# Gated convolution and pooling block with split-float32, Winograd-style matrix products

A Trainium2 kernel in Tile, and a series of changes to it. Each change is traced through the code, then its result is given.

The kernel runs units of matrix steps: a P step multiplies two K tiles into the `PE` banks, and an S step forms seven Winograd-style products over the `PE` and shared `PF` banks. Scalar and Vector split each operand into a float32r high part and a remainder, and three of the four partial products are summed in PSUM. Weights arrive through three `raw` buffers and are split into blocks of `ring` ahead of use by `pump()`, in step order, while the current step multiplies. Epilogues wait in `queue` and are popped between matmul groups, with intermediate results kept in DRAM tiles. Tile tracks the accesses and orders the engines; `replace_by` reuses the SBUF bytes of closed pools.

## The inputs

The reference program's inputs, by name, type and shape:

~~~text
x: float32 [1, 256, 4096]
norm_w: float32 [1, 4096]
w_in: float32 [1, 4096, 20480]
pool_w: float32 [1, 4, 512, 512]
pool_scale: float32 [1, 2048]
conv_w: float32 [1, 3, 2048]
conv_b: float32 [1, 2048]
gate_b: float32 [1, 2, 4096]
w_branch: float32 [1, 2, 2048, 4096]
w_out: float32 [1, 4096, 4096]
final_norm_w: float32 [4096]
~~~

## The kernel

This version passes the check below. Parts that the changes do not touch are left out, as marked.

~~~python
from collections import deque
from contextlib import ExitStack
import concourse.bass as bass
import concourse.tile as tile
from concourse import mybir
from concourse.masks import make_identity
from concourse._compat import with_exitstack
F32 = mybir.dt.float32
F32R = mybir.dt.float32r
BF16 = mybir.dt.bfloat16
AF = mybir.ActivationFunctionType
ALU = mybir.AluOpType
P = 128
T = 256
D = 4096
HALF = D // 2
NU = 1024
NH = 512
EPS = 1e-6
WINDOWS = (2, 4, 8, 16)
KB = 256
NP_X, NS_X = 7, 9
NB = 2
NP_Y, NS_Y = (6, 5), (2, 3)
RING = 64
NRAW = 3
AHEAD = 3
TICK = 6
WARM, WARM_1, WARM_2 = 10, 8, 0
DIRECT_LAST = (1,)
PACE = 5
TAIL = 3
@with_exitstack
def hybrid_block(ctx: ExitStack, tc: tile.TileContext, x, x_t, norm_t, w_first, w_in, pool_w, pool_scale,
# ... lines 35 to 39 left out
    def act(dst, src, func=AF.Copy, **kw):
        return pin(nc.scalar.activation(dst, src, func, **kw))
    def tt(dst, a, b, op):
        return pin(nc.vector.tensor_tensor(out=dst, in0=a, in1=b, op=op))
    def mul(dst, a, b):
        return tt(dst, a, b, ALU.mult)
    def add(dst, a, b):
        return tt(dst, a, b, ALU.add)
    def sub(dst, a, b):
        return tt(dst, a, b, ALU.subtract)
    def stt(dst, a, s, b, op0, op1, **kw):
        return pin(nc.vector.scalar_tensor_tensor(out=dst, in0=a, scalar=s, in1=b, op0=op0, op1=op1, **kw))
    def load(dst, src):
        return pin(nc.sync.dma_start(dst, src))
    def move(dst, src):
        return pin(nc.gpsimd.dma_start(dst, src))
    def move_add(dst, src):
        return pin(nc.gpsimd.dma_start(dst, src, accum_op=ALU.add))
    const = ctx.enter_context(tc.tile_pool(name="const", bufs=1))
    PSUM = bass.MemoryType.PSUM
    psum = ctx.enter_context(tc.tile_pool(name="psum", bufs=1, space=PSUM))
    dram = ctx.enter_context(tc.tile_pool(name="dram", bufs=1, space=bass.MemoryType.DRAM))
    def sb(name, shape, dt=F32):
        return const.tile(shape, dt, name=name)
    arena = sb("arena", [P, (4 * NP_X + 7 * NS_X + 2 * NB) * KB], F32R)
    ring = sb("ring", [P, RING * KB], F32R)
    raw = sb("raw", [P, NRAW, 2 * NU])
    R = sb("R", [P, 2, NU])
    E = sb("E", [P, 2, NU])
    V = sb("V", [P, 2, NH])
# ... lines 70 to 73 left out
    par = sb("par", [P, 64])
    rin = sb("rin", [P, 2])
    rout = sb("rout", [P, 2])
    ossq = sb("ossq", [P, 2, 6])
    PE = [[psum.tile([P, NH], F32, name=f"sums{t}{n}") for n in range(2)] for t in range(2)]
    PF = [psum.tile([P, NH], F32, name=f"shared{i}") for i in range(4)]
    gates_d = dram.tile([2, 4, P, 2, NU], F32, name="gates_d")
    y_d = dram.tile([2, 2, P, 4, 2, T], F32, name="y_d")
    m_d = dram.tile([4, P, 4, 2, T], F32, name="m_d")
    z_d = dram.tile([2, P, 2, NU], F32, name="z_d")
    o_d = dram.tile([3, P, 2, NU], F32, name="o_d")
    lower, upper = {}, {}
    def close(place):
        if place:
            place["stack"].close()
            place.clear()
    def replace_by(name, place=upper):
        close(upper)
        close(place)
        place["stack"] = stack = ExitStack()
        ctx.enter_context(stack)
        return stack.enter_context(tc.tile_pool(name=name, bufs=1))
    Y = replace_by("y", lower).tile([P, 2, NU], F32, name="Y")
    xrows = xf.rearrange("(t p) d -> p t d", p=P)
    xhome = (R, E, Y, R)
    def xc(a, b=None):
        q = flat(xhome[a // 4])[:, a % 4 * 2 * T:((b or a + 1) - 1) % 4 * 2 * T + 2 * T]
        return q if b else q.rearrange("p (k c) -> p k c", k=2)
    def load_x(a, b, queue=None):
        pin((queue or nc.sync).dma_start(xc(a, b), x_t[:, a:b].rearrange("p q k c -> p (q k c)")))
    def flat(q):
        return q.rearrange("p o c -> p (o c)")
    op = replace_by("opening")
    sa = op.tile([P, 8, P], F32, name="sa")
    diag, ones, std = (op.tile([P, P], F32, name=n) for n in ("diag", "ones", "std"))
    rbc = op.tile([P, T], F32, name="rbc")
    warm = V[:, 0, 0:P].bitcast(BF16)
    def p_slot(i):
        return arena[:, 4 * KB * i:4 * KB * (i + 1)].rearrange("p (a k t c) -> p a k t c", a=2, k=2, t=2)
    def s_slot(i):
        n = 9 if i < NB else 7
        o = (4 * NP_X + 7 * i + 2 * min(i, NB)) * KB
        return arena[:, o:o + n * KB].rearrange("p (a o c) -> p a o c", a=2, o=n)
    def sp_slot(i):
        o = (4 * NP_X + 7 * i + 2 * min(i, NB)) * KB
        return arena[:, o:o + 4 * KB].rearrange("p (a k t c) -> p a k t c", a=2, k=2, t=2)
    Q3, Q5, Q6, Q7, A12, A22, A11, A21 = range(8)
    class Operand:
        def __init__(self, kind, view, region):
            self.kind, self.view, self.region = kind, view, region
            self.ready = False
        def block(self, part, i):
            return self.view[:, part, i]
    busy = {}
    class Ring:
        def __init__(self, size):
            self.size, self.head, self.live = size, 0, []
        def alloc(self, n):
            at = self.head if self.head + n <= self.size else 0
            for a, m, _, _ in self.live:
                if at < a + m and a < at + n:
                    return None
            if at == 0 and self.head + n > self.size and any(a >= self.head for a, *_ in self.live):
                return None
            block = [at, n, 0, n]
# ... lines 139 to 141 left out
        def release(self, block, n):
            block[2] += n
            while self.live and self.live[0][2]:
                first = self.live[0]
                first[0] += first[2]
# ... lines 147 to 152 left out
    held = []
    def settle():
        while held:
            held.pop(0)()
    def piece(block, off, n):
        o = (block[0] + off) * KB
        return ring[:, o:o + n * KB]
    class Step:
        def __init__(self, unit, kind, src=None, op=None, **kw):
            self.unit, self.kind, self.src, self.op = unit, kind, src, op
            self.__dict__.update(kw)
            self.raw = None
            self.ending = self.opening = False
            self.pre, self.post, self.first = [], [], []
        def micros(self):
            r = None if self.src is None else self.raw
            def half(n):
                def f(block):
                    self.blocks[n] = block
                    self.h[n] = piece(block, 0, 4).rearrange("p (k n) -> p k n", k=2)
                    self.l[n] = piece(block, 4, 4).rearrange("p (k n) -> p k n", k=2)
                    q = r.rearrange("p (k n) -> p k n", k=2)[:, :, n * NH:(n + 1) * NH]
                    if self is steps[0] and n == 0:
                        act(self.h[n][:, 0], q[:, 0])
                        x_direct(0)
                        for k in range(2):
                            if k:
                                act(self.h[n][:, k], q[:, k])
                            sub(self.l[n][:, k], q[:, k], self.h[n][:, k].bitcast(F32))
                        return
                    if self is steps[0]:
                        for k in range(2):
                            act(self.h[n][:, k], q[:, k])
                            sub(self.l[n][:, k], q[:, k], self.h[n][:, k].bitcast(F32))
                        return
                    act(self.h[n], q)
                    sub(self.l[n], q, self.h[n].bitcast(F32))
# ... lines 190 to 196 left out
                    def f(block):
                        self.blocks[n] = block
                        self.h[n] = piece(block, 0, 4).rearrange("p (k n) -> p k n", k=2)
                        self.l[n] = piece(block, 4, 4).rearrange("p (k n) -> p k n", k=2)
                        act(self.h[n], q[:, :, n * NH:(n + 1) * NH])
                    return f
                def low(n):
                    def f(_):
                        sub(self.l[n], q[:, :, n * NH:(n + 1) * NH], self.h[n].bitcast(F32))
                        settle()
                    return f
                return self.pre + [(8, None, high(0)), (0, None, low(0)), (8, None, high(1)), (0, None, low(1))] + self.post
            if self.kind == "S":
                q = r.rearrange("p (i n) -> p i n", i=4)
                tv = V
                def direct(block):
# ... lines 213 to 215 left out
                    act(self.dh, q[:, 1:4])
                def sums(_):
                    add(tv, q[:, 0:1].to_broadcast([P, 2, NH]), q[:, 1:3])
                    settle()
                    sub(self.dl, q[:, 1:4], self.dh.bitcast(F32))
                    add(q[:, 0], tv[:, 0], q[:, 2])
                def t13(block):
# ... lines 223 to 225 left out
                    act(self.h13, tv)
                    sub(self.l13, tv, self.h13.bitcast(F32))
                def place24(block):
                    self.b24 = block
                    t = piece(block, 0, 8).rearrange("p (i a n) -> p i a n", i=2, a=2)
                    self.h24, self.l24 = t[:, :, 0], t[:, :, 1]
                def t24(_):
                    add(q[:, 1], q[:, 0], q[:, 3])
                    act(self.h24, q[:, 0:2])
                    def low24():
                        sub(self.l24, q[:, 0:2], self.h24.bitcast(F32))
                        self.prepared = True
                    held.append(low24)
                return self.pre + self.post + [(12, None, direct), (0, None, sums), (8, None, t13), (8, None, place24),
                                               (0, lambda: head_of_next(self), t24)]
            if self.kind == "B":
                def parts(block):
                    self.block = block
                    self.h = piece(block, 0, 8).rearrange("p (t n) -> p t n", t=2)
                    self.l = piece(block, 8, 8).rearrange("p (t n) -> p t n", t=2)
                    act(self.h, R)
                    sub(self.l, R, self.h.bitcast(F32))
                    settle()
                return [(16, lambda: self.unit.flags.get("base"), parts)]
            if self.kind == "M":
                g = self.g
                e = E.rearrange("p a n -> p (a n)")[:, g * 1024:(g + 1) * 1024].rearrange(
                    "p (k t) -> p k t", k=4)
                def weights(block):
                    self.bw = block
                    self.h = piece(block, 0, 8).rearrange("p (k n) -> p k n", k=4)
                    self.l = piece(block, 8, 8).rearrange("p (k n) -> p k n", k=4)
                    q = r.rearrange("p (k n) -> p k n", k=4)
                    act(self.h, q)
                    sub(self.l, q, self.h.bitcast(F32))
                    settle()
                def pooled(block):
                    self.ba = block
                    self.ah = piece(block, 0, 4).rearrange("p (k t) -> p k t", k=4)
                    self.al = piece(block, 4, 4).rearrange("p (k t) -> p k t", k=4)
                    act(self.ah, e)
                    sub(self.al, e, self.ah.bitcast(F32))
                return [(16, None, weights), (8, lambda: self.unit.flags.get(f"pooled{g}"), pooled)]
        def groups(self):
            gs = []
            if self in steps[0:2]:
                for n in range(2):
                    order = ((0, 0), (1, 0), (0, 1), (1, 1), (2, 0), (2, 1)) if self is steps[0] and n == 0 else (
                        [(i, k) for i in range(3) for k in range(2)])
                    for i, k in order:
                        for t in range(2):
                            ah, al = self.op.standing(k, t)
                            h, l = self.h[n][:, k], self.l[n][:, k]
                            gs.append([("E", t, n), [((ah, h), (al, h), (ah, l))[i]], None])
                    gs[-1][2] = [(self.blocks[n], 8)]
            elif self.kind == "P":
                order = [(t, n) for n in self.halves for t in self.toks]
                if self.ending or self.opening:
                    order = [(t, n) for t in self.toks for n in self.halves]
                for t, n in order:
# ... lines 286 to 314 left out
    class Unit:
        def __init__(self, name, src, seq, ops, epi, scaled=False, before=None, dst=None):
            self.name, self.scaled, self.before, self.epi, self.dst = name, scaled, before, epi, dst or R
            self.flags = {}
            self.halves = False
            self.added = None
            self.steps = []
            for kind, i in seq:
                if kind in "PS":
                    self.steps.append(Step(self, kind, src(i), ops[i],
                                           toks=(0, 1), halves=(0, 1), final=True, closing=False))
                elif kind == "B":
                    self.steps.append(Step(self, "B", band=i))
                elif kind == "M":
                    self.steps.append(Step(self, "M", pw[i], g=i % 2))
            self.s = any(st.kind == "S" for st in self.steps)
            main = [st for st in self.steps if st.kind in "PS"]
            if main[-1].kind == "S":
                main[-1].closing = True
            self.total, self.seen = {}, {}
            for st in main:
                if st.kind == "P":
                    for t in range(2):
                        for n in range(2):
                            b = ("E", t, n)
                            self.total[b] = self.total.get(b, 0) + 6
                else:
                    for b in (("F", 0, 0), ("E", 0, 0), ("E", 0, 1), ("F", 0, 1), ("F", 1, 0), ("F", 1, 1),
                              ("E", 1, 1)):
                        self.total[b] = self.total.get(b, 0) + 3
        def closed(self, *banks):
            return all(self.seen.get(b, 0) == self.total.get(b, 0) for b in banks)
    SHARED = [("F", t, n) for t in range(2) for n in range(2)]
# ... lines 348 to 350 left out
    def shared(i):
        return PF[i]
    def evacuate(u, t, n):
        dst = E if u.s else u.dst
        kw = dict(scale=rin[:, t:t + 1]) if u.scaled else {}
        act(dst[:, t, n * NH:(n + 1) * NH], PE[t][n], **kw)
    def joins(u, early=True):
        u.flags["joined"] = True
        def q(t, n):
# ... lines 360 to 369 left out
    def halves(fn):
        return [lambda t=t: fn(t) for t in range(2)]
# ... lines 372 to 401 left out
            def f(j=j):
                for i in range(2):
                    for t in range(2):
                        c = (2 * j + i) * P
                        pin(nc.tensor.transpose(shared(j)[:, i * T + t * P:i * T + (t + 1) * P],
                                                src[:, t, c:c + P], ident))
                done(j)
            items.append(f)
        return items
    def pairs(items):
        return [lambda a=a, b=b: (a(), b()) for a, b in zip(items[::2], items[1::2])]
# ... lines 413 to 415 left out
    def chan(tile_):
        return tile_.rearrange("p a n -> p (a n)").rearrange("p (b t) -> p b t", t=T)
    def bankview(j):
        return shared(j).rearrange("p (b t) -> p b t", t=T)
    def gap(n):
        return [None] * n
    def sigmoid_mul():
# ... lines 423 to 450 left out
    def direct_at(i):
        return 7 if i < NP_X + NB else 0
    for i in range(NP_X, NP_X + NS_X):
        d = direct_at(i)
        x_ops[i].standing = standing_s(x_ops[i], ((d, d + 1), (A12, A22)))
    for i in range(NP_X, NP_X + NB):
        m_ops[i].standing = standing_s(m_ops[i], ((A11, 7), (A12, A22)))
    def sequence(np_, ns_):
        ps, ss = list(range(np_)), list(range(np_, np_ + ns_))
        seq = [("P", ps.pop(0)) for _ in range(np_ - max(ns_ - 1, 0) if ns_ else np_)]
        while ss:
            seq.append(("S", ss.pop(0)))
            if ps:
                seq.append(("P", ps.pop(0)))
        return seq
    def spread_sequence(ns_, first=1, last=1):
        n = NP_X + NS_X
        ps, ss = list(range(n - ns_)), list(range(n - ns_, n))
        at = {first + (2 * i + 1) * (n - first - last) // (2 * ns_) for i in range(ns_)}
        return [("S", ss.pop(0)) if i in at else ("P", ps.pop(0)) for i in range(n)]
    def at_places(at):
        n = NP_X + NS_X
        ps, ss = list(range(n - len(at))), list(range(n - len(at), n))
        return [("S", ss.pop(0)) if i in at else ("P", ps.pop(0)) for i in range(n)]
    few = NS_X - NB
    LAST_FIRST = ("cc0",)
    PLACES = {
        "cc0": (2, 4, 6, 8, 10, 13, 15),
        "cz0": (5, 7, 8, 10, 11, 13, 15),
        "cb0": (3, 5, 6, 8, 9, 11, 12, 14, 15),
        "cu1": (4, 5, 7, 9, 10, 12, 13, 14, 15),
        "cc1": (3, 5, 6, 8, 9, 11, 12, 14, 15),
        "cz1": (5, 7, 8, 10, 11, 13, 14, 15),
        "cb1": (3, 5, 6, 8, 9, 11, 12, 14, 15),
        "pz0": (5, 7, 8, 10, 11, 13, 14, 15),
        "pu0": (3, 5, 7, 8, 10, 11, 13, 15),
        "pz1": (3, 5, 6, 8, 9, 11, 12, 14, 15),
        "pu1": (4, 6, 7, 9, 10, 12, 13, 15),
        "g0_0": (3, 5, 6, 8, 9, 11, 12, 14, 15),
        "g1_3": (3, 5, 7, 9, 11, 13, 15),
    }
    GATE = (2, 4, 5, 7, 8, 10, 11, 13, 15)
    def late_sequence(ns_):
        n = NP_X + NS_X
        ps, ss = list(range(n - ns_)), list(range(n - ns_, n))
        seq = [("P", ps.pop(0)) for _ in range(n - 2 * ns_ + 1)]
        while ss:
            seq.append(("S", ss.pop(0)))
            if ps:
                seq.append(("P", ps.pop(0)))
        return seq
    seq_even = spread_sequence(NS_X)
    seq_late = late_sequence(few)
    seq_turned = spread_sequence(NS_X, 5)
    seq_0 = [("P", i) for i in range(NP_X + NS_X)]
    def by_letters(n, kinds):
        ps, ss = iter(range(NP_Y[n])), iter(range(NP_Y[n], ny))
        return [(k, next(ps if k == "P" else ss)) for k in kinds]
    seqs_y = [by_letters(0, "PPPPPSPS"), by_letters(1, "PPPSPSPS")]
    seq_yp = [("P", i) for i in range(ny)]
    def in_unit(name, col, epi, seq=None, **kw):
        def src(i):
            return win[col // NU, i]
        if seq is None:
            seq = at_places(PLACES[name])
            if name in LAST_FIRST:
                pairs_s = [i for k, i in seq if k == 'S']
                pairs_s = iter(pairs_s[1:] + pairs_s[:1])
                seq = [(k, next(pairs_s) if k == 'S' else i) for k, i in seq]
        units.append(Unit(name, src, seq, x_ops, epi, scaled=True, **kw))
        return units[-1]
    def conv_units(c, first=False):
        base = 2 * HALF + c * NU
        def c_epi(u):
# ... lines 525 to 539 left out
        def gate(j):
            y = chan(Y)[:, 2 * j:2 * j + 2]
            mul(y, bankview(j), y)
        def z_epi(u):
            return sigmoid_mul() + [lambda: move(z_d[c], R)]
        def b_epi(u):
            return [lambda: move(E, z_d[c])] + gap(6) + [lambda: mul(R, R, E)] + gap(4) + transposes(R, gate) + [
                lambda: put(y_d[1, c], chan(Y))]
        in_unit(f"cu{c}", base, lambda u: [], seq=seq_0 if first else None, dst=Y)
        in_unit(f"cc{c}", base + 2 * HALF, c_epi)
        in_unit(f"cz{c}", base + 3 * HALF, z_epi)
        in_unit(f"cb{c}", base + HALF, b_epi)
    def pool_units(c):
        def z_epi(u):
            return sigmoid_mul() + [
                lambda: move(E[:, 0], pool_scale[0, None, c * NU:(c + 1) * NU].to_broadcast([P, NU]))
            ] + gap(5) + [lambda: mul(Y, R, E[:, 0:1].to_broadcast([P, 2, NU]))]
        in_unit(f"pz{c}", HALF + c * NU, z_epi)
        in_unit(f"pu{c}", c * NU, lambda u: [])
        return units[-1]
    def make_bands(c):
        nonlocal sa, Y
        if c == 0:
            close(upper)
            close(lower)
            sa = replace_by("own", {}).tile([P, 8, P], F32, name="sa")
            stages[0] = sa[:, 4:8]
            Y = replace_by("y_too", lower).tile([P, 2, NU], F32, name="Y")
            pool = replace_by("bands")
            upper.update(bands=pool.tile([P, 2, T], F32R, name="bands"), edge=pool.tile([P, 2, P], F32R, name="edge"))
            for t in range(16):
                pin(nc.gpsimd.memset(ic[:, t:t + 1], 1.0 / (t + 1)))
        for g in range(2):
            w = WINDOWS[2 * c + g]
            fa, fb = sa[:, 4 + g], flat(sa[:, 2 * g:2 * g + 2])
            pin(nc.gpsimd.memset(fa, 1.0))
            pin(nc.gpsimd.affine_select(out=fa, in_=fa, pattern=[[-1, P]], base=0, channel_multiplier=1,
                                        compare_op=ALU.is_ge, fill=0.0))
            pin(nc.gpsimd.affine_select(out=fa, in_=fa, pattern=[[1, P]], base=w - 1, channel_multiplier=-1,
                                        compare_op=ALU.is_ge, fill=0.0))
            pin(nc.gpsimd.memset(fb, 1.0))
            pin(nc.gpsimd.affine_select(out=fb, in_=fb, pattern=[[1, T]], base=0, channel_multiplier=-1,
                                        compare_op=ALU.is_ge, fill=0.0))
            pin(nc.gpsimd.affine_select(out=fb, in_=fb, pattern=[[-1, T]], base=w - 1, channel_multiplier=1,
                                        compare_op=ALU.is_ge, fill=0.0))
# ... lines 585 to 615 left out
    def mix(st):
        g = st.g
        for t in range(2):
            o = shared(2 * g + t)
            ts = slice(t * P, (t + 1) * P)
            for k in range(4):
                for i, (a, b) in enumerate(((st.ah, st.h), (st.ah, st.l), (st.al, st.h))):
                    pin(nc.tensor.matmul(o, a[:, k, ts], b[:, k], start=(k, i) == (0, 0), stop=(k, i) == (3, 2)))
        rg.release(st.bw, 16)
        rg.release(st.ba, 8)
        cs = slice(g * NH, (g + 1) * NH)
        for t in range(2):
            mul(R[:, t, cs], shared(2 * g + t), Y[:, t, cs])
        if g == 1:
            c = st.c
            def copy(j):
                act(chan(E)[:, 2 * j:2 * j + 2], bankview(j))
            queue.extend(gap(3) + transposes(R, copy) + [lambda: put(y_d[0, c], chan(E))])
    def gate_unit(n, c, before=None):
        def start():
            if before:
                before()
        def epi(u):
            return gap(1) + [
                lambda: act(R, R, AF.Sigmoid), lambda: move(gates_d[n, c], R)]
        seq = None if f"g{n}_{c}" in PLACES else at_places(GATE)
        u = in_unit(f"g{n}_{c}", 6 * HALF + n * D + c * NU, epi, seq=seq, before=start)
        u.halves = True
        u.added = gate_b[0, n, None, None, c * NU:(c + 1) * NU].to_broadcast([P, 2, NU])
        return u
    def branch_unit(n, c):
        def epi(u):
            if n == 0:
                return gap(2) + [lambda: mul(Y, R, Y)]
            items = [lambda t=t: move(E[:, t], gates_d[n, c][:, t]) for t in range(2)] + gap(7)
            def copy(j):
                act(chan(Y)[:, 2 * j:2 * j + 2], bankview(j))
            return items + [lambda: (mul(R[:, 0], R[:, 0], E[:, 0]), add(R[:, 0], R[:, 0], Y[:, 0])), lambda: (mul(R[:, 1], R[:, 1], E[:, 1]), add(R[:, 1], R[:, 1], Y[:, 1]))] + gap(5) + pairs(
                transposes(R, copy)) + [
                lambda: c < 3 and put(m_d[c], chan(Y)), lambda: merged.update({c: now[0] + (STORED if c < 3 else 0)})]
        def src(i):
            return wbr[n, c, i]
        direct = c == 3 and n in DIRECT_LAST
        units.append(Unit(f"b{n}_{c}", src, seq_yp if direct else seqs_y[n], y_last[n] if direct else y_ops[n], epi,
                          before=None if n else lambda: move(Y, gates_d[n, c])))
        return units[-1]
    merged = {}
    OUT = ((5, 7, 8, 10, 11, 13, 15), (2, 4, 6, 7, 9, 11, 12, 13, 15), (2, 4, 6, 7, 9, 11, 13, 15),
           (1, 3, 4, 6, 7, 9, 10, 12))
    def out_unit(c):
        cs = slice(c * NU, (c + 1) * NU)
        def start():
            move(Y[:, 0], final_norm_w[None, cs].to_broadcast([P, NU]))
        def epi(u):
            def square():
                for t in range(2):
                    act(E[:, t], R[:, t], AF.Square, accum_out=ossq[:, t, c:c + 1])
            return gap(1) + [
                square] + halves(lambda t: mul(R[:, t], R[:, t], Y[:, 0])) + [lambda: move(o_d[c], R)]
        def src(i):
            return wout[c, i]
        seq = at_places(OUT[c])
        units.append(Unit(f"o{c}", src, seq, m_ops, epi, before=start))
        units[-1].halves = True
        if c < 3:
            units[-1].added = xrows[:, :, cs]
        return units[-1]
    def ready(o):
        o.ready = True
    def fill_p(o, src):
        return [lambda: act(o.view[:, 0], src),
                lambda: (sub(o.view[:, 1], src, o.view[:, 0].bitcast(F32)), ready(o))]
    def sums_s(q, parts):
        a12, a22, a11, a21 = parts
        sub(q[:, Q5], a21, a22)
        sub(q[:, Q6], q[:, Q5], a11)
        sub(q[:, Q7], a11, a21)
        add(q[:, Q3], a12, q[:, Q6])
    def fill_s(o, parts, groups):
        n = o.view.shape[2]
        groups = [(0, sa[:, 0:4])] + groups
        def split(part):
            for at, g in groups:
                m = min(g.shape[1], n - at)
                h = o.view[:, 0, at:at + m]
                if part == 0:
                    act(h, g[:, 0:m])
                else:
# ... lines 704 to 706 left out
    def fill_direct(o, src):
        if o.kind == "P":
            def split(part):
                for k in range(2):
                    h = o.view[:, 0, 1 - k]
# ... lines 712 to 720 left out
        def __init__(self, o, src, free, ready):
            self.o, self.free, self.ready, self.src = o, free, ready, src
            self.at = self.st = None
# ... lines 724 to 732 left out
        def __init__(self, o, src, free, ready):
            self.o, self.free, self.ready, self.src = o, free, ready, src
            self.at, self.st = None, None
# ... lines 736 to 740 left out
    LANDING, STORED = 8, 7
    def pop_fill(force=False):
        now[0] += 1
        if not phases:
            for f in fills if force or now[0] >= filled[0] + (PACE if len(stages) < 3 else 4) else ():
                if f.free() and (f.ready() if isinstance(f, Direct) else
                                 f.at is not None and (force or now[0] >= f.at + LANDING)):
                    phases.extend(f.fill())
                    filling[0] = f
                    filled[0] = now[0]
                    break
        if phases:
            while phases:
                phases.popleft()()
                if not force:
                    break
            if not phases:
                fills.remove(filling[0])
            return
        used = [f.st for f in fills if f.at is not None]
        st = next((q for q in stages if not any(q is u for u in used)), None)
        to_come = [f for f in fills if f.at is None and not isinstance(f, Direct) and f.ready()]
        if st is not None and to_come:
            nxt = next((f for f in to_come if f.free()), None if used else to_come[0])
            if nxt is not None:
                nxt.fetch(st)
    def later(o, src, free, ready):
        fills.append(Fill(o, src, free, ready))
    conv_units(0, first=True)
    conv_units(1)
# ... lines 771 to 779 left out
    last_y = units[-2], units[-1]
    for c in range(4):
        out_unit(c)
    def insert(u, c, owner):
        main = u.steps
        b = Step(owner, "B", band=c)
        ms = [Step(owner, "M", pw[2 * c + g], g=g, c=c) for g in range(2)]
        psteps = [s for s in main if s.kind == "P"]
        ssteps = [s for s in main if s.kind == "S"]
        seq = psteps[0:2] + [b] + psteps[2:3] + ms + psteps[3:5]
        rest = psteps[5:]
        n = len(ssteps) // (len(rest) + 1)
        while ssteps:
            seq += ssteps[:n] + rest[:1]
            ssteps, rest = ssteps[n:], rest[1:]
        for s in main:
            s.closing = False
        if seq[-1].kind == "S":
            seq[-1].closing = True
        u.steps = seq
    for c in range(2):
        i = units.index(with_band[c])
        insert(units[i + 1], c, units[i])
    steps = [s for u in units for s in u.steps]
# ... lines 804 to 806 left out
    last = units[-1]
    assert all(s.kind == "P" for s in last.steps[-TAIL:])
    tail = last.steps[-TAIL:]
    for u in units:
# ... lines 811 to 816 left out
    def freed(prev):
        return lambda: prev is None or prev.left == 0
    by_region = {o.region: o for o in x_ops}
    pin(nc.vector.memset(warm, 0.0))
# ... lines 821 to 863 left out
    def x_direct(p):
        o = x_ops[p]
        b = xc(p)
        for part in range(2):
            for k in range(2):
# ... lines 869 to 871 left out
                else:
                    at = (direct_at(p), A12)[k]
                    h, l = (o.view[:, a, at:at + 2] for a in range(2))
                if part == 0 and p == 0 and k == 0:
                    pin(nc.vector.tensor_scalar(out=h, in0=q, scalar1=col(p, k), scalar2=None, op0=ALU.mult))
                elif part == 0:
                    act(h, q, scale=col(p, k))
                else:
                    stt(l, q, col(p, k), h.bitcast(F32), ALU.mult, ALU.subtract)
        o.ready = True
    def x_sums(p):
        d = direct_at(p)
        h, l = (x_ops[p].view[:, part].bitcast(F32) for part in range(2))
        add(sa[:, A12:A12 + 2], h[:, A12:A12 + 2], l[:, A12:A12 + 2])
        add(sa[:, A11:A11 + 2], h[:, d:d + 2], l[:, d:d + 2])
        both = sa[:, A12:A12 + 4].rearrange("p (k t) c -> p k (t c)", k=2)
        mul(both, both, rbc[:, None].to_broadcast([P, 2, T]))
        sums_s(sa, [sa[:, i] for i in (A12, A22, A11, A21)])
        mul(sa[:, Q3], sa[:, Q3], std)
    def x_parts(p):
        o = x_ops[p]
        for a, b in ((0, 4), (A11, A21)):
            act(o.view[:, 0, a:b], sa[:, a:b])
        for a, b in ((0, 4), (A11, A21)):
            sub(o.view[:, 1, a:b], sa[:, a:b], o.view[:, 0, a:b].bitcast(F32))
    def before(i, fn, *args):
        steps[i].pre.append((0, None, lambda _: fn(*args)))
    def after(i, fn, *args):
        steps[i].post.append((0, None, lambda _: fn(*args)))
    def at(i, fn, *args):
        steps[i].first.append(lambda: fn(*args))
    squares = {2: 0, 3: 1, 4: 2, 5: 3, 6: 4, 7: 5, 8: 6, 9: 7}
    seconds = {14: 10, 15: 11, 16: 12, 17: 13, 19: 14, 21: 15, 28: 9, 32: 8, 36: 7}
    n0 = len(units[0].steps)
    for i in range(1, n0):
        before(i, x_direct, i)
    for i, c in squares.items():
        after(i, square, c)
    before(6, load_x, 12, 16)
    before(6, load, par, conv_t)
    at(10, sum_squares)
    at(10, rstd)
    at(10, diagonals)
    at(10 + 1, spread)
    at(10 + 1, spread_out)
    for i, p in seconds.items():
        before(i, x_sums, p)
        after(i, x_parts, p)
    before(141, make_bands, 0)
    before(141+2, end_bands, 0)
    loaded = [s for s in steps if s.src is not None]
    for i, s in enumerate(loaded):
        s.load_index = i
    state = dict(limit=0, nl=0, np=0, micros=None, prepared=0, now=0, mm=0)
    queue = deque()
    def issue_load(s):
        i = s.load_index
        r = raw[:, i % NRAW]
# ... lines 930 to 969 left out
    def pump():
        while True:
            moved = False
            nl = state["nl"]
            if nl < len(loaded) and (nl < NRAW or loaded[nl - NRAW].prepared):
                issue_load(loaded[nl])
                state["nl"] += 1
                if nl in x_with:
                    load_x(*x_with[nl])
                moved = True
            i = state["np"]
            if i < len(steps) and i <= state["limit"]:
                s = steps[i]
                if s.src is None or s.raw is not None:
                    moved = micro(s) or moved
                    if not s.todo:
                        if s.kind != "S":
                            s.prepared = True
                        state["np"] += 1
                        moved = True
            if not moved:
                return
# ... lines 992 to 1000 left out
    def multiply(u, st, group):
        b, mm, release = group
        ps = bank_of(b)
        for lhs, rhs in mm:
            n = u.seen.get(b, 0)
            pin(nc.tensor.matmul(ps, lhs, rhs, start=n == 0, stop=n == u.total[b] - 1))
            u.seen[b] = n + 1
        for block, n in release or ():
            rg.release(block, n)
        state["mm"] += len(mm)
# ... lines 1011 to 1020 left out
    warm_up(WARM_1)
    def order_of(seq):
        return [i for _, i in seq]
    def queue_fills():
        owner = dict(by_region)
        def place_of(o):
            prev, owner[o.region] = owner[o.region], o
            return freed(prev)
        def from_y(n, o, i, ready=None):
            later(o, y_d[n, i // 4][:, i % 4].rearrange("p k t -> p (k t)"), place_of(o),
                  ready or (lambda: n == 0 or units_done[0]))
        def from_m(o, i):
            c = i // 4
            if c < 3:
                later(o, m_d[c][:, i % 4].rearrange("p k t -> p (k t)"), place_of(o),
                      lambda: c in merged and now[0] >= merged[c])
            else:
                def src():
                    return chan(Y)[:, 2 * (i % 4):2 * (i % 4) + 2].rearrange("p k (t c) -> p k t c", t=2)
                fills.append(Direct(o, src, place_of(o), lambda: 3 in merged))
        for n in range(2):
            for i in order_of(seqs_y[n]):
                from_y(n, y_ops[n][i], i)
        for n in DIRECT_LAST:
            for i in range(NP_Y[n], ny):
                from_y(n, y_last[n][i], i, lambda: all(o.ready for q in y_ops for o in q))
        for i in order_of(at_places(OUT[0])):
            from_m(m_ops[i], i)
    def run_step(u, st):
        if st.kind == "B":
            band_sums(st)
            state["mm"] += 10
            after_group(u, ("F", 0, 0))
            return
        if st.kind == "M":
            mix(st)
            state["mm"] += 24
            after_group(u, ("F", 0, 0))
            return
        for f in st.first:
            f()
        while not st.op.ready:
            pop_fill(True)
        assert st.kind != "S" or st.op.kind == "S"
        gs = st.groups()
        for i, g in enumerate(gs):
            multiply(u, st, g)
            if i == len(gs) - 1:
                st.op.left -= 1
            if st is not steps[0] or i >= len(gs) // 2 - 1:
                after_group(u, g[0])
            if st is steps[0] and i == len(gs) // 2 - 1:
                warm_up(WARM_2)
    for u in units:
        if u.name == "pu1":
            make_bands(1)
            u.steps[2].first.append(lambda: end_bands(1))
        if u is last_x:
            Y = replace_by("y_b", lower).tile([P, 2, NU], F32, name="Y")
            stages.append(replace_by("more").tile([P, 4, P], F32, name="sb"))
            in_y = [Y.rearrange("p a n -> p (a n)")[:, i * 4 * P:(i + 1) * 4 * P].rearrange("p (k c) -> p k c", k=4) for i in range(2)]
            stages.extend(in_y)
        if u is last:
            break
        for st in u.steps:
            if not st.prepared:
                settle()
            assert st.prepared, (u.name, st.kind)
            run_step(u, st)
            state["now"] += 1
            if u is last_x and st is u.steps[12]:
                units_done[0] = True
            if u.s and not u.flags.get("joined") and st is not u.steps[-1] and u.closed(*SHARED):
                assert not queue, u.name
                queue.extend(joins(u))
            pump()
            if u is units[units.index(last_x) - 1] and st is u.steps[14]:
                queue_fills()
            if u.before and st is u.steps[len(u.steps) * 3 // 4]:
                assert not queue, u.name
                if u.name == "b0_0":
                    del stages[2:]
                    assert not any(f.st is q for f in fills for q in in_y)
                u.before()
        while queue:
            f = queue.popleft()
            if f:
                f()
        combine(u)
        queue.extend(u.epi(u))
        state["mm"] = 0
        pump()
    last_raw = len(loaded)
    parked = {}
    def unpark(c):
        i = last_raw + c
        parked[c] = raw[:, i % NRAW].rearrange("p (t n) -> p t n", t=2)
        load(parked[c], o_d[c])
    lead = last.steps[:-TAIL]
    combined = False
    for st in lead:
        if not st.prepared:
            settle()
        assert st.prepared, (last.name, st.kind)
        run_step(last, st)
        state["now"] += 1
        pump()
        if st is lead[len(lead) // 2]:
            assert not queue
            last.before()
        if not combined and last.closed(*SHARED):
            combined = True
            while queue:
                f = queue.popleft()
                if f:
                    f()
            move(E, xrows[:, :, 3 * NU:])
            join(last)
            queue.extend([None] * 8 + [lambda: add(R, R, E)])
            root = sb("root", [P, 1])
            queue.extend([lambda: act(root, rin[:, 0:1], AF.Sqrt)])
    while queue:
        f = queue.popleft()
        if f:
            f()
# ... lines 1146 to 1150 left out
    def finish_half(t, n):
        for i in range(1 + n):
            finish_part(t, n, i)
        if n == 0:
            mul(E[:, t, 0:NH], R[:, t, 0:NH], Y[:, 0, 0:NH])
    def finish_part(t, n, i, sums=True):
        w = NH // (1 + n)
        if True:
# ... lines 1159 to 1214 left out
_OUTS = [((1, 256, 4096), "float32")]
def _layout(i):
    import numpy as _np
    def by_step(w, pairs, units):
        return w.reshape(pairs, 2, P, units, NU).transpose(3, 0, 2, 1, 4)
    return {
        "x": i["x"],
        "x_t": i["x"][0].T.reshape(D // T, 2, P, T).transpose(2, 0, 1, 3),
        "norm_t": i["norm_w"][0].reshape(-1, P).T,
        "w_first": i["w_in"][0][:2 * T, 2 * HALF:2 * HALF + NU].reshape(2, 2, P, 2, NH).transpose(0, 3, 1, 2, 4),
        "w_in": by_step(i["w_in"][0], D // T, -1),
        "pool_w": i["pool_w"][0].reshape(4, 4, P, NH).transpose(0, 2, 1, 3),
        "pool_scale": i["pool_scale"],
        "conv_t": _np.concatenate([i["conv_w"][0].reshape(-1, P), i["conv_b"][0].reshape(-1, P)]).T,
        "gate_b": i["gate_b"],
        "w_branch": _np.stack([by_step(w, HALF // T, -1) for w in i["w_branch"][0]]),
        "w_out": by_step(i["w_out"][0], D // T, -1),
        "final_norm_w": i["final_norm_w"],
    }
def kernel(**inputs):
    import numpy as _np
    import concourse.bacc as _bacc
    import concourse.tile as _tile
    from concourse import mybir as _mybir
    from concourse.bass_utils import run_bass_kernel_spmd as _run
    nc = _bacc.Bacc("TRN2", target_bir_lowering=False, num_devices=1,
                     dynamic_dma_scratch_size=4096)
    arrays, args = {}, []
    for name, a in _layout({n: _np.asarray(a) for n, a in inputs.items()}).items():
        a = _np.ascontiguousarray(a)
        arrays[f"in_{name}_dram"] = a
        args.append(nc.dram_tensor(f"in_{name}_dram", a.shape, _mybir.dt.from_np(a.dtype), kind="ExternalInput").ap())
    for i, (shape, dtype) in enumerate(_OUTS):
        dt = _mybir.dt.from_np(_np.dtype(dtype))
        args.append(nc.dram_tensor(f"out_{i}_dram", shape, dt, kind="ExternalOutput").ap())
    with _tile.TileContext(nc) as tc:
# ... lines 1251 to 1254 left out
~~~

## The check

Each version is built for the chip and then run in the instruction-level simulator with its race detector on. The run must end, and the outputs must be finite and agree with the reference within bounds. A version can fail by a data race (a PSUM bank conflict among them), a semaphore race, a deadlock, NaN or inf, wrong values, a read of memory that it has not written, or a refusal by the build. The simulator fills memory that was never written with NaN and refuses most reads of bytes that still belong to an earlier tile. Tile gives a tile its slot at its first write; tiles of one tag take their slots in the order in which the code first writes them, while other ready work may be reordered; a deadlock over slots is found when the kernel is built.

## Change 1, to the kernel above

~~~diff
--- before.py
+++ after.py
@@ -258,7 +258,6 @@
                     q = r.rearrange("p (k n) -> p k n", k=4)
                     act(self.h, q)
                     sub(self.l, q, self.h.bitcast(F32))
-                    settle()
                 def pooled(block):
                     self.ba = block
                     self.ah = piece(block, 0, 4).rearrange("p (k t) -> p k t", k=4)
@@ -473,21 +472,27 @@
         ps, ss = list(range(n - len(at))), list(range(n - len(at), n))
         return [("S", ss.pop(0)) if i in at else ("P", ps.pop(0)) for i in range(n)]
     few = NS_X - NB
-    LAST_FIRST = ("cc0",)
+    LAST_FIRST = ('cc0',)
     PLACES = {
-        "cc0": (2, 4, 6, 8, 10, 13, 15),
+        "cc0": (2, 4, 6, 7, 10, 12, 15),
         "cz0": (5, 7, 8, 10, 11, 13, 15),
-        "cb0": (3, 5, 6, 8, 9, 11, 12, 14, 15),
-        "cu1": (4, 5, 7, 9, 10, 12, 13, 14, 15),
+        "cb0": (1, 3, 5, 6, 8, 11, 12, 14, 15),
+        "cu1": (4, 5, 7, 9, 10, 11, 12, 14, 15),
         "cc1": (3, 5, 6, 8, 9, 11, 12, 14, 15),
-        "cz1": (5, 7, 8, 10, 11, 13, 14, 15),
-        "cb1": (3, 5, 6, 8, 9, 11, 12, 14, 15),
-        "pz0": (5, 7, 8, 10, 11, 13, 14, 15),
-        "pu0": (3, 5, 7, 8, 10, 11, 13, 15),
-        "pz1": (3, 5, 6, 8, 9, 11, 12, 14, 15),
-        "pu1": (4, 6, 7, 9, 10, 12, 13, 15),
-        "g0_0": (3, 5, 6, 8, 9, 11, 12, 14, 15),
-        "g1_3": (3, 5, 7, 9, 11, 13, 15),
+        "cz1": (5, 7, 8, 10, 12, 13, 14, 15),
+        "cb1": (3, 6, 8, 9, 11, 12, 14, 15),
+        "pz0": (5, 6, 8, 10, 11, 12, 14, 15),
+        "pu0": (3, 6, 7, 8, 10, 11, 13, 14),
+        "pz1": (3, 6, 8, 9, 10, 11, 12, 14, 15),
+        "pu1": (4, 5, 6, 9, 10, 12, 13, 15),
+        "g0_0": (3, 6, 8, 9, 10, 12, 14, 15),
+        "g1_0": (2, 4, 5, 7, 8, 9, 11, 13, 15),
+        "g0_1": (2, 4, 6, 7, 8, 10, 11, 13, 15),
+        "g1_1": (2, 4, 5, 7, 10, 11, 13, 15),
+        "g0_2": (1, 5, 6, 7, 9, 10, 11, 13, 15),
+        "g1_2": (2, 5, 6, 7, 8, 10, 13, 14, 15),
+        "g0_3": (2, 5, 6, 7, 8, 10, 11, 14, 15),
+        "g1_3": (3, 6, 7, 9, 11, 13, 14),
     }
     GATE = (2, 4, 5, 7, 8, 10, 11, 13, 15)
     def late_sequence(ns_):
@@ -638,7 +643,7 @@
         def epi(u):
             return gap(1) + [
                 lambda: act(R, R, AF.Sigmoid), lambda: move(gates_d[n, c], R)]
-        seq = None if f"g{n}_{c}" in PLACES else at_places(GATE)
+        seq = None
         u = in_unit(f"g{n}_{c}", 6 * HALF + n * D + c * NU, epi, seq=seq, before=start)
         u.halves = True
         u.added = gate_b[0, n, None, None, c * NU:(c + 1) * NU].to_broadcast([P, 2, NU])
~~~

The change moves the S steps in most PLACES entries, gives every gate unit its own entry, and drops the settle() after an M step's weights. Two things are to be checked: whether joins, queued where pu0 and g1_3 close their SHARED banks before the final P step, combines only finished sums, and whether longer runs of S steps still fit in ring so that every step is prepared when run.

`multiply` counts matmuls in `u.seen`, and `closed(*SHARED)` compares the four `F` banks with `total`, which takes 3 per S step. A P step adds 6 to the `E` banks only. In `pu0` the last of 8 S steps stands at 14, so each `F` bank has 24 of 24 there; `g1_3` has 21 of 21 after its seventh. The P step at 15 touches no `F` bank, so those sums are final. The `E` banks still lack 6 each, and `combine(u)` stands after the loop over `u.steps`.

An S step takes 12 + 8 + 8 = 28 of 64 ring blocks, and `multiply` releases them with its groups. Preparation goes in step order, so once step k has run, a step k+1 that still wants blocks is the only step that holds any: 20 blocks held, 8 wanted and a skipped end under 12 stay below 40. Runs of four, as in `cu1` and `cz1`, therefore fit. A pending `low24` is run by the loop's `settle()`. Before each M, `insert` puts P steps whose `low` already settles, so the dropped call had nothing to run.

Verdict: it passes the check.

Result: the version passed the check.

## Change 2, to the kernel above

This one passes the check and is taken as given; a later change starts from it.

~~~diff
--- before.py
+++ after.py
@@ -1083,8 +1083,6 @@
         if u is last:
             break
         for st in u.steps:
-            if not st.prepared:
-                settle()
             assert st.prepared, (u.name, st.kind)
             run_step(u, st)
             state["now"] += 1
@@ -1119,8 +1117,6 @@
     lead = last.steps[:-TAIL]
     combined = False
     for st in lead:
-        if not st.prepared:
-            settle()
         assert st.prepared, (last.name, st.kind)
         run_step(last, st)
         state["now"] += 1
@@ -1238,7 +1234,7 @@
     from concourse import mybir as _mybir
     from concourse.bass_utils import run_bass_kernel_spmd as _run
     nc = _bacc.Bacc("TRN2", target_bir_lowering=False, num_devices=1,
-                     dynamic_dma_scratch_size=4096)
+                     dynamic_dma_scratch_size=2048)
     arrays, args = {}, []
     for name, a in _layout({n: _np.asarray(a) for n, a in inputs.items()}).items():
         a = _np.ascontiguousarray(a)
~~~

## Change 3, on top of change 1

~~~diff
--- before.py
+++ after.py
@@ -20,9 +20,9 @@
 WINDOWS = (2, 4, 8, 16)
 KB = 256
 NP_X, NS_X = 7, 9
-NB = 2
+NB = 1
 NP_Y, NS_Y = (6, 5), (2, 3)
-RING = 64
+RING = 66
 NRAW = 3
 AHEAD = 3
 TICK = 6
@@ -80,6 +80,7 @@
     gates_d = dram.tile([2, 4, P, 2, NU], F32, name="gates_d")
     y_d = dram.tile([2, 2, P, 4, 2, T], F32, name="y_d")
     m_d = dram.tile([4, P, 4, 2, T], F32, name="m_d")
+    late_d = dram.tile([P, 5, P], F32, name="late_d")
     z_d = dram.tile([2, P, 2, NU], F32, name="z_d")
     o_d = dram.tile([3, P, 2, NU], F32, name="o_d")
     lower, upper = {}, {}
@@ -122,8 +123,14 @@
         def __init__(self, kind, view, region):
             self.kind, self.view, self.region = kind, view, region
             self.ready = False
+            self.more = None
+            self.more_ready = False
         def block(self, part, i):
-            return self.view[:, part, i]
+            if self.kind == "S":
+                return self.view[:, part, i]
+            if i in self.more:
+                return self.more[i][:, part]
+            return self.view[:, part, {A12: 0, A22: 0, A11: 1, A21: 1}[i], i in (A22, A21)]
     busy = {}
     class Ring:
         def __init__(self, size):
@@ -245,7 +252,6 @@
                     self.l = piece(block, 8, 8).rearrange("p (t n) -> p t n", t=2)
                     act(self.h, R)
                     sub(self.l, R, self.h.bitcast(F32))
-                    settle()
                 return [(16, lambda: self.unit.flags.get("base"), parts)]
             if self.kind == "M":
                 g = self.g
@@ -565,6 +571,7 @@
     def make_bands(c):
         nonlocal sa, Y
         if c == 0:
+            x_ops[LATE].more_ready = False
             close(upper)
             close(lower)
             sa = replace_by("own", {}).tile([P, 8, P], F32, name="sa")
@@ -643,7 +650,7 @@
         def epi(u):
             return gap(1) + [
                 lambda: act(R, R, AF.Sigmoid), lambda: move(gates_d[n, c], R)]
-        seq = None
+        seq = None if f"g{n}_{c}" in PLACES else at_places(GATE)
         u = in_unit(f"g{n}_{c}", 6 * HALF + n * D + c * NU, epi, seq=seq, before=start)
         u.halves = True
         u.added = gate_b[0, n, None, None, c * NU:(c + 1) * NU].to_broadcast([P, 2, NU])
@@ -665,7 +672,7 @@
                           before=None if n else lambda: move(Y, gates_d[n, c])))
         return units[-1]
     merged = {}
-    OUT = ((5, 7, 8, 10, 11, 13, 15), (2, 4, 6, 7, 9, 11, 12, 13, 15), (2, 4, 6, 7, 9, 11, 13, 15),
+    OUT = ((5, 7, 8, 10, 11, 13, 14, 15), (2, 4, 6, 7, 9, 11, 12, 13, 15), (2, 4, 5, 7, 8, 10, 11, 13, 15),
            (1, 3, 4, 6, 7, 9, 10, 12))
     def out_unit(c):
         cs = slice(c * NU, (c + 1) * NU)
@@ -680,6 +687,10 @@
         def src(i):
             return wout[c, i]
         seq = at_places(OUT[c])
+        if c == 1:
+            late_s = [i for k, i in seq if k == 'S']
+            late_s = iter(late_s[1:] + late_s[:1])
+            seq = [(k, next(late_s) if k == 'S' else i) for k, i in seq]
         units.append(Unit(f"o{c}", src, seq, m_ops, epi, before=start))
         units[-1].halves = True
         if c < 3:
@@ -899,6 +910,41 @@
             act(o.view[:, 0, a:b], sa[:, a:b])
         for a, b in ((0, 4), (A11, A21)):
             sub(o.view[:, 1, a:b], sa[:, a:b], o.view[:, 0, a:b].bitcast(F32))
+    LATE = NP_X - 1
+    def late_sums():
+        o = x_ops[LATE]
+        h, l = (o.view[:, part].bitcast(F32) for part in range(2))
+        q = sa[:, 4:8].rearrange("p (k t) c -> p k t c", t=2)
+        add(q, h, l)
+        q = q.rearrange("p k t c -> p k (t c)")
+        mul(q, q, rbc[:, None].to_broadcast([P, 2, T]))
+        sums_s(sa, [sa[:, i] for i in range(4, 8)])
+        mul(sa[:, Q3], sa[:, Q3], std)
+        move(late_d[:, 0:4], sa[:, 0:4])
+        move(late_d[:, 4], sa[:, A11])
+    def late_place(pool, o, blocks):
+        n = len(blocks)
+        q = pool.tile([P, 2, n, P], F32R, name="sums")
+        o.more = {b: q[:, :, i] for i, b in enumerate(blocks)}
+        return q
+    def late_split(o, place, src):
+        q = []
+        return [lambda: (q.append(place()), act(q[0][:, 0], src)),
+                lambda: (sub(q[0][:, 1], src, q[0][:, 0].bitcast(F32)), setattr(o, "more_ready", True))]
+    early = []
+    def early_place():
+        pool = replace_by("early")
+        src = pool.tile([P, 5, P], F32, name="early_src")
+        move(src, late_d)
+        early.extend(late_split(x_ops[LATE], lambda: late_place(pool, x_ops[LATE], (Q3, Q5, Q6, Q7, A11)), src))
+    late = []
+    def late_m():
+        nonlocal Y
+        pool = replace_by("late_m", lower)
+        stages.pop()
+        Y = pool.tile([P, 1, NU], F32, name="Y")
+        sums_s(sa, [sa[:, i] for i in range(4, 8)])
+        late.append(late_place(pool, m_ops[LATE], (Q3, Q5, Q6, Q7)))
     def before(i, fn, *args):
         steps[i].pre.append((0, None, lambda _: fn(*args)))
     def after(i, fn, *args):
@@ -906,7 +952,7 @@
     def at(i, fn, *args):
         steps[i].first.append(lambda: fn(*args))
     squares = {2: 0, 3: 1, 4: 2, 5: 3, 6: 4, 7: 5, 8: 6, 9: 7}
-    seconds = {14: 10, 15: 11, 16: 12, 17: 13, 19: 14, 21: 15, 28: 9, 32: 8, 36: 7}
+    seconds = {14: 10, 15: 11, 16: 12, 17: 13, 19: 14, 21: 15, 28: 9, 35: 8, 38: 7}
     n0 = len(units[0].steps)
     for i in range(1, n0):
         before(i, x_direct, i)
@@ -922,6 +968,10 @@
     for i, p in seconds.items():
         before(i, x_sums, p)
         after(i, x_parts, p)
+    before(23, late_sums)
+    before(40, early_place)
+    before(41, lambda: early[0]())
+    before(42, lambda: early[1]())
     before(141, make_bands, 0)
     before(141+2, end_bands, 0)
     loaded = [s for s in steps if s.src is not None]
@@ -1066,7 +1116,7 @@
             f()
         while not st.op.ready:
             pop_fill(True)
-        assert st.kind != "S" or st.op.kind == "S"
+        assert st.kind != "S" or st.op.kind == "S" or st.op.more_ready
         gs = st.groups()
         for i, g in enumerate(gs):
             multiply(u, st, g)
@@ -1101,6 +1151,15 @@
             pump()
             if u is units[units.index(last_x) - 1] and st is u.steps[14]:
                 queue_fills()
+            if u.name == "g0_0" and st is u.steps[2]:
+                move(sa[:, 0:5], late_d)
+            if u.name == "g0_0" and st is u.steps[8]:
+                queue.extend(late_split(x_ops[LATE], lambda: late_place(
+                    replace_by("late", lower), x_ops[LATE], (Q3, Q5, Q6, Q7, A11)), sa[:, 0:5]))
+            if u.name == "o1" and st is u.steps[4]:
+                assert not fills
+                move(flat(sa[:, 4:8]), m_d[LATE // 4][:, LATE % 4].rearrange("p k t -> p (k t)"))
+                queue.extend(gap(7) + [late_m] + late_split(m_ops[LATE], lambda: late[0], sa[:, 0:4]))
             if u.before and st is u.steps[len(u.steps) * 3 // 4]:
                 assert not queue, u.name
                 if u.name == "b0_0":
~~~

The change sets NB to 1 and RING to 66, adds sum blocks for operand LATE kept through late_d, and adjusts OUT and seconds. Two things are to be checked: whether every P step that uses x_ops[8], in cz0 and g1_3 included, reads its direct blocks before x_parts(8) reuses them, and whether early_place closes the opening pool only after the last use of sa, rbc and std.

With `NB = 1`, `direct_at(8)` is 0, so the standing blocks of `x_ops[8]` are 0 and 1 for k = 0. `x_parts(8)`, in the post list of step 35, writes blocks 0:4 with Q3, Q5, Q6 and Q7. `cz0` keeps seven S places, (5, 7, 8, 10, 11, 13, 15), so its P steps use operands 0 to 8, and the ninth P stands at place 14, step 46. Step 35 must be prepared before it runs, so the write is issued eleven steps earlier. Step 46 multiplies its k = 0 weights by Q3 and Q5 instead of the direct blocks. `g1_3`, also with seven S places, does the same at its place 15. The assertion in `run_step` tests S steps only, and all the data are written and finite, so nothing stops the run.

`early_place` stands at 40, `late_sums` at 23, and the last `x_sums` and `x_parts` pair at 38. The opening pool closes after its users. The `z` factor and the last gate are wrong, and the output with them.

Verdict: it gives wrong values.

Result: the version gave wrong values.

~~~text
output 0 (1, 256, 4096): relative error 2.531e-01 (under 2e-2 is asked for); farthest at (0, 114, 3677): 11.684126853942871 for -3.8268625736236572
~~~

## Change 4, on top of change 2

~~~diff
--- before.py
+++ after.py
@@ -20,9 +20,9 @@
 WINDOWS = (2, 4, 8, 16)
 KB = 256
 NP_X, NS_X = 7, 9
-NB = 2
+NB = 1
 NP_Y, NS_Y = (6, 5), (2, 3)
-RING = 64
+RING = 66
 NRAW = 3
 AHEAD = 3
 TICK = 6
@@ -80,6 +80,7 @@
     gates_d = dram.tile([2, 4, P, 2, NU], F32, name="gates_d")
     y_d = dram.tile([2, 2, P, 4, 2, T], F32, name="y_d")
     m_d = dram.tile([4, P, 4, 2, T], F32, name="m_d")
+    late_d = dram.tile([P, 5, P], F32, name="late_d")
     z_d = dram.tile([2, P, 2, NU], F32, name="z_d")
     o_d = dram.tile([3, P, 2, NU], F32, name="o_d")
     lower, upper = {}, {}
@@ -122,8 +123,14 @@
         def __init__(self, kind, view, region):
             self.kind, self.view, self.region = kind, view, region
             self.ready = False
+            self.more = None
+            self.more_ready = False
         def block(self, part, i):
-            return self.view[:, part, i]
+            if self.kind == "S":
+                return self.view[:, part, i]
+            if i in self.more:
+                return self.more[i][:, part]
+            return self.view[:, part, {A12: 0, A22: 0, A11: 1, A21: 1}[i], i in (A22, A21)]
     busy = {}
     class Ring:
         def __init__(self, size):
@@ -473,21 +480,21 @@
         ps, ss = list(range(n - len(at))), list(range(n - len(at), n))
         return [("S", ss.pop(0)) if i in at else ("P", ps.pop(0)) for i in range(n)]
     few = NS_X - NB
-    LAST_FIRST = ("cc0",)
+    LAST_FIRST = ("cc0", "cz0")
     PLACES = {
         "cc0": (2, 4, 6, 8, 10, 13, 15),
-        "cz0": (5, 7, 8, 10, 11, 13, 15),
+        "cz0": (5, 7, 8, 10, 11, 13, 14, 15),
         "cb0": (3, 5, 6, 8, 9, 11, 12, 14, 15),
         "cu1": (4, 5, 7, 9, 10, 12, 13, 14, 15),
         "cc1": (3, 5, 6, 8, 9, 11, 12, 14, 15),
         "cz1": (5, 7, 8, 10, 11, 13, 14, 15),
         "cb1": (3, 5, 6, 8, 9, 11, 12, 14, 15),
         "pz0": (5, 7, 8, 10, 11, 13, 14, 15),
-        "pu0": (3, 5, 7, 8, 10, 11, 13, 15),
-        "pz1": (3, 5, 6, 8, 9, 11, 12, 14, 15),
-        "pu1": (4, 6, 7, 9, 10, 12, 13, 15),
-        "g0_0": (3, 5, 6, 8, 9, 11, 12, 14, 15),
-        "g1_3": (3, 5, 7, 9, 11, 13, 15),
+        "pu0": (3, 5, 7, 8, 10, 11, 13, 14, 15),
+        "pz1": (3, 5, 7, 8, 10, 11, 13, 15),
+        "pu1": (3, 5, 7, 8, 10, 11, 13, 14, 15),
+        "g0_0": (3, 5, 7, 8, 10, 11, 13, 15),
+        "g1_3": (3, 5, 7, 9, 10, 11, 13, 15),
     }
     GATE = (2, 4, 5, 7, 8, 10, 11, 13, 15)
     def late_sequence(ns_):
@@ -560,6 +567,7 @@
     def make_bands(c):
         nonlocal sa, Y
         if c == 0:
+            x_ops[LATE].more_ready = False
             close(upper)
             close(lower)
             sa = replace_by("own", {}).tile([P, 8, P], F32, name="sa")
@@ -660,7 +668,7 @@
                           before=None if n else lambda: move(Y, gates_d[n, c])))
         return units[-1]
     merged = {}
-    OUT = ((5, 7, 8, 10, 11, 13, 15), (2, 4, 6, 7, 9, 11, 12, 13, 15), (2, 4, 6, 7, 9, 11, 13, 15),
+    OUT = ((5, 7, 8, 10, 11, 13, 14, 15), (2, 4, 6, 7, 9, 11, 12, 13, 15), (2, 4, 5, 7, 8, 10, 11, 13, 15),
            (1, 3, 4, 6, 7, 9, 10, 12))
     def out_unit(c):
         cs = slice(c * NU, (c + 1) * NU)
@@ -675,6 +683,10 @@
         def src(i):
             return wout[c, i]
         seq = at_places(OUT[c])
+        if c == 1:
+            late_s = [i for k, i in seq if k == 'S']
+            late_s = iter(late_s[1:] + late_s[:1])
+            seq = [(k, next(late_s) if k == 'S' else i) for k, i in seq]
         units.append(Unit(f"o{c}", src, seq, m_ops, epi, before=start))
         units[-1].halves = True
         if c < 3:
@@ -894,6 +906,41 @@
             act(o.view[:, 0, a:b], sa[:, a:b])
         for a, b in ((0, 4), (A11, A21)):
             sub(o.view[:, 1, a:b], sa[:, a:b], o.view[:, 0, a:b].bitcast(F32))
+    LATE = NP_X - 1
+    def late_sums():
+        o = x_ops[LATE]
+        h, l = (o.view[:, part].bitcast(F32) for part in range(2))
+        q = sa[:, 4:8].rearrange("p (k t) c -> p k t c", t=2)
+        add(q, h, l)
+        q = q.rearrange("p k t c -> p k (t c)")
+        mul(q, q, rbc[:, None].to_broadcast([P, 2, T]))
+        sums_s(sa, [sa[:, i] for i in range(4, 8)])
+        mul(sa[:, Q3], sa[:, Q3], std)
+        move(late_d[:, 0:4], sa[:, 0:4])
+        move(late_d[:, 4], sa[:, A11])
+    def late_place(pool, o, blocks):
+        n = len(blocks)
+        q = pool.tile([P, 2, n, P], F32R, name="sums")
+        o.more = {b: q[:, :, i] for i, b in enumerate(blocks)}
+        return q
+    def late_split(o, place, src):
+        q = []
+        return [lambda: (q.append(place()), act(q[0][:, 0], src)),
+                lambda: (sub(q[0][:, 1], src, q[0][:, 0].bitcast(F32)), setattr(o, "more_ready", True))]
+    early = []
+    def early_place():
+        pool = replace_by("early")
+        src = pool.tile([P, 5, P], F32, name="early_src")
+        move(src, late_d)
+        early.extend(late_split(x_ops[LATE], lambda: late_place(pool, x_ops[LATE], (Q3, Q5, Q6, Q7, A11)), src))
+    late = []
+    def late_m():
+        nonlocal Y
+        pool = replace_by("late_m", lower)
+        stages.pop()
+        Y = pool.tile([P, 1, NU], F32, name="Y")
+        sums_s(sa, [sa[:, i] for i in range(4, 8)])
+        late.append(late_place(pool, m_ops[LATE], (Q3, Q5, Q6, Q7)))
     def before(i, fn, *args):
         steps[i].pre.append((0, None, lambda _: fn(*args)))
     def after(i, fn, *args):
@@ -901,7 +948,7 @@
     def at(i, fn, *args):
         steps[i].first.append(lambda: fn(*args))
     squares = {2: 0, 3: 1, 4: 2, 5: 3, 6: 4, 7: 5, 8: 6, 9: 7}
-    seconds = {14: 10, 15: 11, 16: 12, 17: 13, 19: 14, 21: 15, 28: 9, 32: 8, 36: 7}
+    seconds = {14: 10, 15: 11, 16: 12, 17: 13, 19: 14, 21: 15, 28: 9, 35: 8, 38: 7}
     n0 = len(units[0].steps)
     for i in range(1, n0):
         before(i, x_direct, i)
@@ -917,6 +964,10 @@
     for i, p in seconds.items():
         before(i, x_sums, p)
         after(i, x_parts, p)
+    before(23, late_sums)
+    before(40, early_place)
+    before(41, lambda: early[0]())
+    before(42, lambda: early[1]())
     before(141, make_bands, 0)
     before(141+2, end_bands, 0)
     loaded = [s for s in steps if s.src is not None]
@@ -1061,7 +1112,7 @@
             f()
         while not st.op.ready:
             pop_fill(True)
-        assert st.kind != "S" or st.op.kind == "S"
+        assert st.kind != "S" or st.op.kind == "S" or st.op.more_ready
         gs = st.groups()
         for i, g in enumerate(gs):
             multiply(u, st, g)
~~~

The change sets NB to 1 and RING to 66, reorders several units, and adds late_sums and early_place, which keep operand LATE's sums through late_d. Two things are to be checked: whether early_place closes the opening pool only after every use of sa, rbc and std, and whether x_ops[8] serves as a P operand only before x_parts(8) writes over its direct blocks.

`early_place`, in the pre list of step 40, closes `upper` and with it `sa`, `rbc` and `std`. Micros of the pre and post lists run in step order through `np`. `late_sums` stands at 23, and the last `x_sums` and `x_parts` pair, p = 7, at 38; `early[0]` and `early[1]` read `early_src`. Every such use therefore precedes the close. The new pool takes 2.5 + 5 = 7.5 KB where the opening took 6.5 KB; `arena` loses the 2 KB that `ring` gains, and the version it starts from had freed 2 KB of scratch.

`direct_at(8)` is now 0, and `x_parts(8)` overwrites blocks 0:4 in the post list of step 35. Of the units that multiply `x_ops`, only `cu0` and `cc0` have fewer than eight S places; `cc0` uses `x_ops[8]` as its ninth P, place 14, step 30. Holding steps 31 to 35 takes 28 + 4 * 16 = 92 of 66 blocks, so step 31 has already multiplied when that post entry is reached, and the reads of step 30 are issued first. The rotated `cz0` takes `x_ops[8]` as S at step 47.

Verdict: it passes the check.

Result: the version passed the check.

## Change 5, on top of change 4

~~~diff
--- before.py
+++ after.py
@@ -483,11 +483,11 @@
     LAST_FIRST = ("cc0", "cz0")
     PLACES = {
         "cc0": (2, 4, 6, 8, 10, 13, 15),
-        "cz0": (5, 7, 8, 10, 11, 13, 14, 15),
+        "cz0": (4, 6, 8, 9, 11, 12, 14, 15),
         "cb0": (3, 5, 6, 8, 9, 11, 12, 14, 15),
         "cu1": (4, 5, 7, 9, 10, 12, 13, 14, 15),
         "cc1": (3, 5, 6, 8, 9, 11, 12, 14, 15),
-        "cz1": (5, 7, 8, 10, 11, 13, 14, 15),
+        "cz1": (4, 6, 8, 9, 11, 12, 14, 15),
         "cb1": (3, 5, 6, 8, 9, 11, 12, 14, 15),
         "pz0": (5, 7, 8, 10, 11, 13, 14, 15),
         "pu0": (3, 5, 7, 8, 10, 11, 13, 14, 15),
@@ -668,7 +668,7 @@
                           before=None if n else lambda: move(Y, gates_d[n, c])))
         return units[-1]
     merged = {}
-    OUT = ((5, 7, 8, 10, 11, 13, 14, 15), (2, 4, 6, 7, 9, 11, 12, 13, 15), (2, 4, 5, 7, 8, 10, 11, 13, 15),
+    OUT = ((3, 5, 6, 8, 9, 11, 13, 15), (2, 4, 6, 7, 9, 11, 12, 13, 15), (2, 4, 5, 7, 8, 10, 11, 13, 15),
            (1, 3, 4, 6, 7, 9, 10, 12))
     def out_unit(c):
         cs = slice(c * NU, (c + 1) * NU)
@@ -798,12 +798,13 @@
         ms = [Step(owner, "M", pw[2 * c + g], g=g, c=c) for g in range(2)]
         psteps = [s for s in main if s.kind == "P"]
         ssteps = [s for s in main if s.kind == "S"]
-        seq = psteps[0:2] + [b] + psteps[2:3] + ms + psteps[3:5]
-        rest = psteps[5:]
-        n = len(ssteps) // (len(rest) + 1)
+        seq = psteps[0:2] + [b] + psteps[2:3] + ms + psteps[3:4]
+        rest = psteps[4:]
         while ssteps:
-            seq += ssteps[:n] + rest[:1]
-            ssteps, rest = ssteps[n:], rest[1:]
+            seq.append(ssteps.pop(0))
+            if rest:
+                seq.append(rest.pop(0))
+        seq += rest
         for s in main:
             s.closing = False
         if seq[-1].kind == "S":
@@ -948,7 +949,7 @@
     def at(i, fn, *args):
         steps[i].first.append(lambda: fn(*args))
     squares = {2: 0, 3: 1, 4: 2, 5: 3, 6: 4, 7: 5, 8: 6, 9: 7}
-    seconds = {14: 10, 15: 11, 16: 12, 17: 13, 19: 14, 21: 15, 28: 9, 35: 8, 38: 7}
+    seconds = {14: 10, 15: 11, 16: 12, 17: 13, 19: 14, 21: 15, 28: 9, 37: 8, 45: 7}
     n0 = len(units[0].steps)
     for i in range(1, n0):
         before(i, x_direct, i)
@@ -1134,6 +1135,8 @@
         if u is last:
             break
         for st in u.steps:
+            if not st.prepared:
+                settle()
             assert st.prepared, (u.name, st.kind)
             run_step(u, st)
             state["now"] += 1
@@ -1145,6 +1148,15 @@
             pump()
             if u is units[units.index(last_x) - 1] and st is u.steps[14]:
                 queue_fills()
+            if u.name == "g0_0" and st is u.steps[2]:
+                move(sa[:, 0:5], late_d)
+            if u.name == "g0_0" and st is u.steps[8]:
+                queue.extend(late_split(x_ops[LATE], lambda: late_place(
+                    replace_by("late", lower), x_ops[LATE], (Q3, Q5, Q6, Q7, A11)), sa[:, 0:5]))
+            if u.name == "o1" and st is u.steps[4]:
+                assert not fills
+                move(flat(sa[:, 4:8]), m_d[LATE // 4][:, LATE % 4].rearrange("p k t -> p (k t)"))
+                queue.extend(gap(7) + [late_m] + late_split(m_ops[LATE], lambda: late[0], sa[:, 0:4]))
             if u.before and st is u.steps[len(u.steps) * 3 // 4]:
                 assert not queue, u.name
                 if u.name == "b0_0":
@@ -1168,6 +1180,8 @@
     lead = last.steps[:-TAIL]
     combined = False
     for st in lead:
+        if not st.prepared:
+            settle()
         assert st.prepared, (last.name, st.kind)
         run_step(last, st)
         state["now"] += 1
@@ -1285,7 +1299,7 @@
     from concourse import mybir as _mybir
     from concourse.bass_utils import run_bass_kernel_spmd as _run
     nc = _bacc.Bacc("TRN2", target_bir_lowering=False, num_devices=1,
-                     dynamic_dma_scratch_size=2048)
+                     dynamic_dma_scratch_size=4096)
     arrays, args = {}, []
     for name, a in _layout({n: _np.asarray(a) for n, a in inputs.items()}).items():
         a = _np.ascontiguousarray(a)
~~~

The change spaces S steps differently, shortens insert's run of P steps after M, moves two seconds entries later, and adds the LATE hooks, settle() calls and 4096-byte scratch. Two things are to be checked: whether transposes queued by mix leave the shared banks before the next S step accumulates there, and whether sa, rbc and std are still allocated when step 45 runs x_sums(7), given early_place at 40.

After its second M, `mix` queues `gap(3)`, four transpose items and a `put`, and `insert` now leaves one P step before the first S. The `PF` banks are tiles of a pool that stays open throughout, and Tile orders their accesses as traced. A late transpose there could spoil sums.

`early_place` at 40 closes the opening pool, while `before(45, x_sums)` and `after(45, x_parts)` with p = 7 still use `sa`, `rbc` and `std`. Both pools cannot stand together: 203 KB of large constants, `Y` 8, opening 6.5 and early 7.5 exceed 220. So `move(src, late_d)` waits for the opening's release, which depends on all accessors, those of step 45 included. The `sub` of `early[1]`, issued through `pin` at 42, needs `early_src`. The `add` of `x_sums(7)` is issued through `pin` behind it; if `pin`, whose lines are left out, keeps the order of the code, the add stays behind, as Vector's queue is strict FIFO (the Trainium skill, "PSUM — Partial Sum Buffer"). The move waits for the release, the release for the add, the add for the sub, and the sub for the move.

Verdict: it deadlocks.

Result: the version deadlocked.

~~~text
DeadlockException: Deadlock detected!
  line 1311, in kernel: with _tile.TileContext(nc) as tc:
~~~
